# A change to a kernel

A Trainium2 kernel in Tile. Each change is traced through the code before it is run; then its result is given, and at the end why.

## The inputs

From the reference program:

~~~python
D_MODEL = 2048
BATCH = 1
SEQ = 512
DEPTH = 1
N_HEADS = 8
HEAD_DIM = 64
V_DIM = 2 * HEAD_DIM
ATTN_WIDTH = N_HEADS * V_DIM
Q_BLOCK = 128
CONV_CH = 1024
CONV_K = 31
D_FF = 5632
FFN_CONV_K = 3
PLE_DIM = 256
EPS = 1e-6
LN_EPS = 1e-5
Q_COLS = N_HEADS * 2 * HEAD_DIM
K_COLS = N_HEADS * 2 * HEAD_DIM
V_COLS = N_HEADS * V_DIM
GLU_COLS = 2 * CONV_CH
GATE_COLS = 2 * D_MODEL
IN_COLS = Q_COLS + K_COLS + V_COLS + GLU_COLS + GATE_COLS
kernel_name = "hybrid_diffattn_conformer_convffn_block"
_first_inputs = setup_inputs
~~~

The reference program's inputs, by name, type and shape:

~~~text
x: float32 [1, 512, 2048]
p: float32 [1, 1, 512, 256]
g_mix: float32 [1, 2048]
w_in: float32 [1, 2048, 9216]
lam_q1: float32 [1, 64]
lam_k1: float32 [1, 64]
lam_q2: float32 [1, 64]
lam_k2: float32 [1, 64]
g_subln: float32 [1, 128]
w_attn_br: float32 [1, 1024, 2048]
conv_w: float32 [1, 31, 1024]
conv_b: float32 [1, 1024]
ln_g: float32 [1, 1024]
ln_b: float32 [1, 1024]
w_conv_br: float32 [1, 1024, 2048]
w_o: float32 [1, 2048, 2048]
g_ffn: float32 [1, 2048]
w_up: float32 [1, 2048, 11264]
ffn_conv_w: float32 [1, 3, 11264]
ffn_conv_b: float32 [1, 11264]
w_down: float32 [1, 5632, 2048]
g_ple: float32 [1, 2048]
w_ple_gate: float32 [1, 2048, 2048]
w_ple_proj: float32 [1, 256, 2048]
g_final: float32 [2048]
~~~

## The kernel

This version passes the check below. Parts that the changes do not touch are left out, as marked.

~~~python
from contextlib import ExitStack
import numpy as np
import concourse.bacc as bacc
import concourse.bass as bass
import concourse.tile as tile
from concourse import mybir
from concourse.bass_utils import run_bass_kernel_spmd
from concourse.masks import make_identity
F32 = mybir.dt.float32
F32R = mybir.dt.float32r
AF = mybir.ActivationFunctionType
ALU = mybir.AluOpType
AX = mybir.AxisListType
P = 128
S = 512
D = 2048
KD = D // P
NH = 8
CC = 1024
KC = CC // P
CK = 31
DFF = 5632
KF = DFF // P
PLE = 256
EPS = 1e-6
LN_EPS = 1e-5
LAM_INIT = 0.8 - 0.6
AHEAD, LP, LA = 16.0, 2, 4
OUTS = [[2 * g, 2 * g + 1, 2 * g + 8, 2 * g + 9] for g in range(4)]
PARTS = [12, 12, 10, 10]
H = S // 2
LEFT, RIGHT = slice(0, H), slice(H, S)
ORDER = [1, 2, 6, 5, 7, 3, 4]
ALL, TOK_A, TOK_B = slice(0, S), slice(0, 256), slice(256, S)
CB = 6
KEPT = 5
WARM = 8
OUT = [2, 4, 4, 4, 2]
SLOTS = 78
RAWS = 8
C_GFFN, C_GPLE, C_GFIN = 0, 16, 32
C_CW = 48
C_CB = C_CW + KC * CK
C_LG = C_CB + KC
C_LB = C_LG + KC
C_FW = C_LB + KC
C_FB = C_FW + 2 * KF * 3
C_GS = C_FB + 2 * KF
C_LAM = C_GS + 1
NPAR = C_LAM + 256
class Group:
    def __init__(self, w, rhs, evict, tok=False, before=None, ns=ALL, keep=None):
        self.ns = ns
        self.w, self.rhs, self.evict, self.tok, self.before = w, rhs, evict, tok, before
        self.n = w.shape[0]
        self.nm = w.shape[3] // P
        self.keep = keep
class Pair:
    n = 7
    def __init__(self, w, rhs, evict, before=None, after=None):
        self.w, self.rhs, self.evict, self.before, self.after = w, rhs, evict, before, after
        self.kh = w.shape[2]
        self.raw, self.cut, self.ps, self.c = {}, {}, {}, {}
class Kernel:
    def __init__(self, tc, ctx, t):
        self.tc, self.nc, self.t = tc, tc.nc, t
        pool = lambda name, bufs, **k: ctx.enter_context(tc.tile_pool(name=name, bufs=bufs, **k))
        self.const = pool("const", 1)
        self.slots = pool("slots", SLOTS)
        self.wraw = pool("wraw", RAWS)
        self.whi = pool("whi", 3)
        self.wlo = pool("wlo", 3)
        self.small = pool("small", 4)
        self.mm = pool("mm", 5, space=bass.MemoryType.PSUM)
        self.aux = pool("aux", 3, space=bass.MemoryType.PSUM)
        self.dram = pool("dram", 1, space=bass.MemoryType.DRAM)
        self.bg = []
    def A(self, dt=F32):
        return self.slots.tile([P, S], dt, tag="a", name="a")
    def X(self):
        return self.aux.tile([P, S], F32, tag="x", name="x")
    def sm(self, n=4, tag="s"):
        return self.small.tile([P, n], F32, tag=tag + str(n), name="sm")
    def D(self, name):
        return self.dram.tile([P, S], F32, tag=name, name=name)
    def load(self, out, in_):
        self.tc.keep_in_program_order(self.nc.sync.dma_start(out=out, in_=in_))
    def add_bg(self, gen, rate=1):
        self.bg.append((gen, rate))
        return gen
    def pump(self):
        for item in list(self.bg):
            gen, rate = item
            for _ in range(rate):
                try:
                    next(gen)
                except StopIteration:
                    self.bg.remove(item)
                    break
    def drain(self, gen):
        for item in list(self.bg):
            if item[0] is gen:
                for _ in gen:
                    pass
                if item in self.bg:
                    self.bg.remove(item)
    def split(self, src, scale=None):
        nc = self.nc
        hi, lo = self.A(F32R), self.A(F32R)
        if scale is None:
            nc.scalar.activation(hi, src, AF.Copy)
            nc.vector.tensor_tensor(lo, src, hi.bitcast(F32), op=ALU.subtract)
        else:
            nc.scalar.activation(hi, src, AF.Copy, scale=scale)
            nc.vector.scalar_tensor_tensor(lo, src, scale, hi.bitcast(F32), op0=ALU.mult, op1=ALU.subtract)
        return hi, lo
    def operands(self, T, q, b1, b2):
        nc = self.nc
        def put(p, src, sign=1.0):
            t = T[p][q] = self.A(F32R)
            if sign == 1.0:
                nc.scalar.activation(t[:, LEFT], src, AF.Copy)
                nc.vector.tensor_tensor(t[:, RIGHT], src, t.bitcast(F32)[:, LEFT], op=ALU.subtract)
            else:
                nc.scalar.activation(t[:, LEFT], src, AF.Copy, scale=sign)
                nc.vector.scalar_tensor_tensor(t[:, RIGHT], src, sign, t.bitcast(F32)[:, LEFT], op0=ALU.mult, op1=ALU.subtract)
        u, v = self.A(), self.A()
        nc.gpsimd.tensor_tensor(u[:, LEFT], b1[:, LEFT], b1[:, RIGHT], op=ALU.subtract)
        nc.gpsimd.tensor_tensor(v[:, LEFT], u[:, LEFT], b2[:, RIGHT], op=ALU.add)
        nc.gpsimd.tensor_tensor(u[:, RIGHT], b2[:, RIGHT], b1[:, RIGHT], op=ALU.subtract)
        nc.gpsimd.tensor_tensor(v[:, RIGHT], v[:, LEFT], b2[:, LEFT], op=ALU.subtract)
        put(1, b1[:, LEFT])
        yield
        put(2, b2[:, LEFT])
        yield
        put(6, v[:, LEFT], -1.0)
        yield
        put(5, u[:, LEFT])
        yield
        put(7, u[:, RIGHT])
        yield
        put(3, b2[:, RIGHT])
        yield
        put(4, v[:, RIGHT])
        yield
    def ones_times(self, parts):
        ps = self.X()
        for n, x in enumerate(parts):
            ins = self.nc.tensor.matmul(ps, lhsT=self.onesr, rhs=x, start=n == 0, stop=n == 1)
            if n == 0:
                self.tc.keep_in_program_order(ins)
        return ps
    def colsum(self, acc):
        nc = self.nc
        parts = self.split(acc)
        yield from self.rest(2)
        ps, d, ss = self.ones_times(parts), self.A(), self.sm()
        for j in range(4):
            nc.vector.tensor_tensor(d[:, j * P:(j + 1) * P], ps[:, j * P:(j + 1) * P], self.ident, op=ALU.mult)
        nc.vector.tensor_reduce(ss, d.rearrange("p (a b) -> p a b", a=4), axis=AX.X, op=ALU.add)
        return ss
    def rest(self, n):
        for _ in range(n):
            yield
    def colsum_now(self, acc, js):
        nc = self.nc
        ps = self.X()
        for n, j in enumerate(js):
            nc.tensor.matmul(ps[:, n:n + 1], lhsT=acc[:, j * P:(j + 1) * P], rhs=self.ones[:, 0:1], start=True, stop=True)
        return ps[:, 0:len(js)]
    def rsqrt(self, ss, scale, eps, n=4):
        nc = self.nc
        v, r, a, r2 = (self.sm(n) for _ in range(4))
        nc.vector.tensor_scalar(v, ss, scale, eps, op0=ALU.mult, op1=ALU.add)
        nc.gpsimd.tensor_tensor(r, v, self.mhalf[:, :n], op=ALU.pow)
        nc.vector.scalar_tensor_tensor(a, v, -0.5, r, op0=ALU.mult, op1=ALU.mult)
        nc.vector.tensor_tensor(a, a, r, op=ALU.mult)
        nc.vector.scalar_tensor_tensor(r2, a, 1.5, r, op0=ALU.add, op1=ALU.mult)
        return r2
    def diag(self, r, n):
        nc = self.nc
        d = self.A()
        for j in range(n):
            nc.vector.tensor_scalar(d[:, j * P:(j + 1) * P], self.ident, r[:, j:j + 1], None, op0=ALU.mult)
        return d
    def bcast(self, r, n=4):
        parts = self.split(self.diag(r, 4))
        yield from self.rest(n)
        b = self.A()
        self.nc.scalar.activation(b, self.ones_times(parts), AF.Copy)
        return b
    def bcast_now(self, r, n):
        d, ps = self.diag(r, n), self.X()
        self.nc.tensor.matmul(ps[:, :n * P], lhsT=self.ones, rhs=d[:, :n * P], start=True, stop=True)
        return ps
    def square_add(self, src, acc):
        nc = self.nc
        if acc is None:
            acc = self.A()
            nc.scalar.activation(acc, src, AF.Square)
        else:
            q = self.A()
            nc.scalar.activation(q, src, AF.Square)
            nc.vector.tensor_tensor(acc, acc, q, op=ALU.add)
        return acc
    def run(self, groups):
        nc = self.nc
        chunks = [(g, c) for g in groups for c in range(g.n)]
        raws, preps, tiles = {}, {}, {}
        begun = set()
        work = [g.kh * 0.347 if isinstance(g, Pair) else 1.36 * g.nm for g, _ in chunks]
        def cut(hi, lo, w):
            nc.scalar.activation(hi, w, AF.Copy)
            nc.vector.tensor_tensor(lo, w, hi.bitcast(F32), op=ALU.subtract)
        def dma(i, kks=(slice(0, 2),)):
            if i < len(chunks):
                g, c = chunks[i]
                if isinstance(g, Pair):
                    for h in {0: (0,), 1: (1,), 2: (2, 3)}.get(c, ()):
                        g.raw[h] = self.wraw.tile([P, g.kh, P], F32, tag="w", name="wraw")
                        self.load(out=g.raw[h], in_=g.w[h])
                    return
                if i not in raws:
                    raws[i] = self.wraw.tile([P, 2, S], F32, tag="w", name="wraw")
                for kk in kks:
                    self.load(out=raws[i][:, kk, :g.nm * P], in_=g.w[c][:, kk])
        def loads(i):
            t, j = 0.0, i + 1
            while j < len(chunks) and t < AHEAD and j < i + 7:
                if j not in begun:
                    begun.add(j)
                    dma(j)
                t += work[j]
                j += 1
        def sums(i):
            if i >= len(chunks) or not isinstance(chunks[i][0], Pair):
                return
            g, c = chunks[i]
            add = lambda o, x, y: nc.gpsimd.tensor_tensor(o, x, y, op=ALU.add)
            if c == 2:
                a11, a21, a22 = g.raw[0], g.raw[2], g.raw[3]
                s1 = g.raw[4] = self.wraw.tile([P, g.kh, P], F32, tag="w", name="wraw")
                add(s1, a21, a22)
                add(a21, a21, a11)
                add(a11, a11, s1)
            elif c == 5:
                add(g.raw[1], g.raw[1], g.raw[0])
        def prep(i, kks=(slice(0, 2),)):
            if i >= len(chunks):
                return
            g, c = chunks[i]
            if isinstance(g, Pair):
                hi = self.whi.tile([P, g.kh, P], F32R, tag="w", name="whi")
                lo = self.wlo.tile([P, g.kh, P], F32R, tag="w", name="wlo")
                cut(hi, lo, g.raw[{1: 0, 2: 1, 6: 0, 5: 4, 7: 2, 3: 1, 4: 3}[ORDER[c]]])
                g.cut[c] = hi, lo
                return
            raw = raws[i]
            n = g.nm * P
            if g.keep is not None and c < KEPT:
                preps[i] = [self.A(F32R) for _ in range(2)], [self.A(F32R) for _ in range(2)]
                for hi, lo, w in zip(*preps[i], (raw[:, 0], raw[:, 1])):
                    cut(hi, lo, w)
                return
            if i not in preps:
                tiles[i] = (self.whi.tile([P, 2, S], F32R, tag="w", name="whi"),
                            self.wlo.tile([P, 2, S], F32R, tag="w", name="wlo"))
                preps[i] = [[x[:, kk] for kk in range(2)] for x in tiles[i]]
            hi, lo = tiles[i]
            for kk in kks:
                cut(hi[:, kk, :n], lo[:, kk, :n], raw[:, kk, :n])
        loadx = self.start(dma, prep)
        begun.update(range(3))
        for i, (g, c) in enumerate(chunks):
            for _ in range(2):
                next(loadx, None)
            loads(i)
            prep(i + LP)
            sums(i + LA)
            raws.pop(i, None)
            tiles.pop(i, None)
            if c == 0 and g.before:
                g.before()
            if isinstance(g, Pair):
                self.pair_step(g, c)
                self.pump()
                continue
            if c == 0:
                g.ps = [self.mm.tile([P, S], F32, tag="m", name="m") for _ in range(g.nm)]
            wh, wl = preps.pop(i)
            if g.keep is not None:
                g.keep.append((wh, wl))
            for kk in range(2):
                k = 2 * c + kk
# ... lines 295 to 301 left out
        for m in range(g.nm):
            g.ps[m] = self.mm.tile([P, S], F32, tag="m", name="m")
# ... lines 304 to 307 left out
                    self.pump()
            g.evict(m, g.ps[m])
    def pair_step(self, g, c):
        nc, p = self.nc, ORDER[c]
        name = {1: "b", 6: "b", 7: "b", 4: "b", 2: "a", 5: "c", 3: "c"}[p]
        new = name not in g.ps
        if new:
            g.ps[name] = self.mm.tile([P, S], F32, tag="m", name="m")
        ps = g.ps[name]
        hi, lo = g.cut.pop(c)
        for k in range(g.kh):
            t = g.rhs(p, k)
            nc.tensor.matmul(ps, lhsT=hi[:, k], rhs=t, start=new and k == 0, stop=False, skip_group_check=True)
            nc.tensor.matmul(ps[:, LEFT], lhsT=lo[:, k], rhs=t[:, LEFT], start=False, stop=k == g.kh - 1, skip_group_check=True)
        if p in (1, 6, 5, 4):
            x = g.c[p] = self.A()
            nc.scalar.activation(x, ps, AF.Copy)
        elif p == 2:
            nc.vector.tensor_tensor(g.c[1], ps, g.c[1], op=ALU.add)
        elif p == 7:
            nc.vector.tensor_tensor(g.c[5], ps, g.c[5], op=ALU.add)
        else:
            nc.vector.tensor_tensor(g.c[6], ps, g.c[6], op=ALU.add)
        if p == 4:
            g.evict(g.c[1], g.c[6], g.c[4], g.c[5])
        if g.after:
            g.after(c)
    def products(self, g, m, k, wh, wl, first, last):
        nc = self.nc
        xh, xl = g.rhs(k)
        ms = slice(m * P, (m + 1) * P)
        if g.tok:
            a = ((xh[:, ms], wh), (xh[:, ms], wl), (xl[:, ms], wh))
        else:
            a = ((wh[:, ms], xh[:, g.ns]), (wh[:, ms], xl[:, g.ns]), (wl[:, ms], xh[:, g.ns]))
        out = g.ps[m] if g.tok else g.ps[m][:, :g.ns.stop - g.ns.start]
        for n, (l, r) in enumerate(a):
            nc.tensor.matmul(out, lhsT=l, rhs=r, start=first and n == 0, stop=last and n == 2)
    def start(self, dma, prep):
        nc, t = self.nc, self.t
        gm = self.const.tile([P, KD], F32, name="gm")
        nc.scalar.dma_start(out=gm, in_=t["g_mix"])
        warm = self.const.tile([P, 1], F32, name="warm")
        nc.vector.memset(warm, 0.0)
        nc.scalar.activation(warm, warm, AF.Exp)
        z, ps = self.A(F32R), self.X()
        nc.vector.memset(z.bitcast(F32), 0.0)
        for _ in range(WARM):
            nc.tensor.matmul(ps, lhsT=z[:, :P], rhs=z, start=True, stop=True)
        self.xs, xr = [], []
        def load(k):
            xr.append(self.A())
            self.load(out=xr[k], in_=t["xT"][:, k, :])
            self.xs.append(self.split(xr[k], gm[:, k:k + 1]))
        def rest():
            for k in range(4, KD):
                load(k)
                yield
        for kk in range(2):
            load(kk)
            dma(0, [kk])
            prep(0, [kk])
        for k in range(2, 4):
            load(k)
        for i in range(1, 3):
            dma(i)
            if i < LP:
                prep(i)
        self.ident = self.const.tile([P, P], F32, name="ident")
        make_identity(nc, self.ident)
        self.ones = self.const.tile([P, P], F32, name="ones")
        nc.gpsimd.memset(self.ones, 1.0)
        self.onesr = self.const.tile([P, P], F32R, name="onesr")
        nc.vector.tensor_copy(self.onesr, self.ones)
        self.mhalf = self.const.tile([P, 4], F32, name="mhalf")
        nc.gpsimd.memset(self.mhalf, -0.5)
        self.par = self.const.tile([P, NPAR], F32, name="par")
        def stats():
            acc = None
            for k in range(KD):
                while len(xr) <= k:
                    yield
                if k == 8:
                    self.constants()
                acc = self.square_add(xr[k], acc)
                xr[k] = None
                if k < 6 or k % 2:
                    yield
            ss = yield from self.colsum(acc)
            self.r1 = self.rsqrt(ss, 1.0 / D, EPS)
            self.rb1 = yield from self.bcast(self.r1)
        self.g_stats = self.add_bg(stats())
        return rest()
    def constants(self):
        nc, t = self.nc, self.t
        self.load(out=self.par, in_=t["par"])
        self.dist = self.const.tile([P, S], F32, name="dist")
        nc.gpsimd.iota(self.dist, pattern=[[-1, S]], base=384, channel_multiplier=1, allow_small_or_imprecise_dtypes=True)
        nc.gpsimd.affine_select(out=self.dist, in_=self.dist, pattern=[[-1, S]], compare_op=ALU.is_ge, fill=1e37, base=384, channel_multiplier=1)
        lp, ls = self.const.tile([P, 128], F32, name="lamp"), self.sm(2)
        for c in range(2):
            o = C_LAM + 128 * c
            nc.vector.tensor_tensor(lp[:, 64 * c:64 * c + 64], self.par[:, o:o + 64], self.par[:, o + 64:o + 128], op=ALU.mult)
        nc.vector.tensor_reduce(ls, lp.rearrange("p (a b) -> p a b", a=2), axis=AX.X, op=ALU.add)
        le = self.sm(2)
        nc.scalar.activation(le, ls, AF.Exp)
        self.nlam = self.const.tile([P, 1], F32, name="nlam")
        nc.vector.tensor_tensor(self.nlam, le[:, 1:2], le[:, 0:1], op=ALU.subtract)
        nc.vector.tensor_scalar(self.nlam, self.nlam, -LAM_INIT, None, op0=ALU.add)
        self.gsub = self.const.tile([P, 1], F32, name="gsub")
        nc.vector.tensor_scalar(self.gsub, self.col(C_GS), 1.0 - LAM_INIT, None, op0=ALU.mult)
    def col(self, c):
        return self.par[:, c:c + 1]
    def attention(self):
        nc = self.nc
        units = [(h, i) for h in range(NH) for i in range(4)]
        live = {}
# ... lines 425 to 449 left out
        def transposes(h, i):
            a = live.pop((h, i))
            w = (i + 1) * P
            ps, at = self.X(), self.A()
            for b in range(i + 1):
                nc.tensor.transpose(out=ps[:, b * P:(b + 1) * P], in_=a[:, b * P:(b + 1) * P], identity=self.ident)
            nc.scalar.activation(at[:, :w], ps[:, :w], AF.Copy)
            live[h, i] = at
        def values(h, i):
            at = live.pop((h, i))
            ps = self.X()
            hv = slice((h % 4) * P, (h % 4 + 1) * P)
            for b in range(i + 1):
                nc.tensor.matmul(ps[:, :P], lhsT=at[:, b * P:(b + 1) * P], rhs=self.v[h // 4][b][:, hv], start=b == 0, stop=b == i)
            _, ss, o = live[h]
            oi = o[:, i * P:(i + 1) * P]
            nc.scalar.activation(oi, ps[:, :P], AF.Copy)
            sq = self.small.tile([P, P], F32, tag="sq", name="sq")
            nc.scalar.activation(sq, oi, AF.Square, accum_out=ss[:, i:i + 1])
        def finish(h):
            _, ss, o = live.pop(h)
            r = self.rsqrt(ss, 1.0 / P, EPS)
            for i in range(4):
                oi = o[:, i * P:(i + 1) * P]
                nc.vector.tensor_scalar(oi, oi, r[:, i:i + 1], None, op0=ALU.mult)
            yield
            ps, of = self.X(), self.A()
            for i in range(4):
                nc.tensor.transpose(out=ps[:, i * P:(i + 1) * P], in_=o[:, i * P:(i + 1) * P], identity=self.ident)
            nc.scalar.activation(of, ps, AF.Copy, scale=self.gsub)
            self.os[h] = self.split(of)
# ... lines 481 to 535 left out
        rb = yield from self.bcast(self.rsqrt(ss, 1.0 / CC, LN_EPS), CB)
# ... lines 537 to 547 left out
    def build(self):
        nc, t = self.nc, self.t
        wi = t["w_in"]
        groups = []
        self.q, self.k, self.v = {}, {}, {}
        self.os, self.us, self.cs = {}, {}, {}
        rhs_x = lambda k: self.xs[k]
        def ev_v(half):
            def f(ps):
                vs = [self.A() for _ in ps]
                if half == 0:
                    for v, p in zip(vs, ps):
                        nc.scalar.activation(v, p, AF.Copy)
                else:
                    scale_v(vs, ps)
                self.v[half] = vs
            return f
        def scale_v(vs, src):
            for tb in range(4):
                nc.vector.tensor_scalar(vs[tb], src[tb], self.r1[:, tb:tb + 1], None, op0=ALU.mult)
        def scaled(ps, rb):
            a = self.A()
            nc.vector.tensor_tensor(a, ps, rb, op=ALU.mult)
            return a
        def ev_qk(h0):
            def f(ps):
                if h0 == 0:
                    self.drain(self.g_stats)
                    scale_v(self.v[0], self.v[0])
                z = [scaled(p, self.rb1) for p in ps]
                self.add_bg(heads(h0, z))
            return f
# ... lines 580 to 609 left out
        def ev_glu(i):
            def f(ps):
                z = [scaled(p, self.rb1) for p in (ps[2], ps[3], ps[0], ps[1])]
                for j in range(2):
                    nc.scalar.activation(z[j], z[j], AF.Sigmoid)
                    nc.vector.tensor_tensor(z[2 + j], z[2 + j], z[j], op=ALU.mult)
                    self.us[2 * i + j] = z[2 + j]
            return f
# ... lines 618 to 620 left out
        def ev_gate(dst, mg):
            def f(ps):
                for m in range(4):
                    z = scaled(ps[m], self.rb1)
                    nc.scalar.activation(z, z, AF.Sigmoid)
                    dst[4 * mg + m] = z
            return f
        def ev_attn(mg):
            def f(ps):
                for m in range(4):
                    z = ga[4 * mg + m]
                    nc.vector.tensor_tensor(z, ps[m], z, op=ALU.mult)
            return f
        ms = {}
        def ev_conv(mg):
            def chain(zs):
                for m, z in zs:
                    nc.vector.tensor_tensor(z, z, ga.pop(m), op=ALU.add)
                    ms[m] = self.split(z)
                    yield
            def f(ps):
                zs = []
                for m in range(4):
                    z = gc.pop(4 * mg + m)
                    nc.vector.tensor_tensor(z, ps[m], z, op=ALU.mult)
                    zs.append((4 * mg + m, z))
                self.chain(chain(zs))
            return f
        self.chains = []
        for mg in range(4):
            groups.append(Group(wi[10 + mg], rhs_x, ev_gate(ga, mg)))
        for mg in range(4):
            groups.append(Group(t["w_attn"][mg], lambda k: self.os[k], ev_attn(mg),
                                before=(lambda: self.drain(self.g_attn)) if mg == 0 else None))
        for mg in range(4):
            groups.append(Group(wi[14 + mg], rhs_x, ev_gate(gc, mg)))
        def before_conv():
            self.drain(self.g_conv)
            self.xs = None
        for mg in range(4):
            groups.append(Group(t["w_conv"][mg], lambda k: self.cs[k], ev_conv(mg), before=before_conv if mg == 0 else None))
        x1d, T2 = {}, {p: {} for p in ORDER}
        self.x1 = {}
        xr = {}
        later = []
        def load_res(mg):
            def f():
                if mg == 0:
                    self.finish_chains()
                for m in OUTS[mg]:
                    xr[m] = self.A()
                    self.load(out=xr[m], in_=t["xT"][:, m, :])
                if mg == 3:
                    load_p()
            return f
        def ev_res(mg):
            def chain():
                h = {}
                for m in OUTS[mg]:
                    self.nacc = self.square_add(xr[m], self.nacc)
                    h[m] = self.A()
                    nc.scalar.activation(h[m], xr[m], AF.Copy, scale=self.col(C_GFFN + m))
                    x1d[m] = self.D(f"x1d{m}")
                    self.load(out=x1d[m], in_=xr[m])
                    yield
                for q in OUTS[mg][:2]:
                    ops = self.operands(T2, q, h[q], h[q + 8])
                    if mg < 2:
                        yield from ops
                    else:
                        later.append(ops)
            def f(ps):
                for m, p in zip(OUTS[mg], ps):
                    nc.vector.tensor_tensor(xr[m], p, xr[m], op=ALU.add)
                self.chain(chain())
            return f
        def scales():
            yield from stats("rb2")()
            self.nrb2 = self.A()
            nc.scalar.activation(self.nrb2, self.rb2, AF.Copy, scale=-1.0)
        self.nacc = None
        def stats(name):
            def f():
                ss = yield from self.colsum(self.nacc)
                self.nacc = None
                b = yield from self.bcast(self.rsqrt(ss, 1.0 / D, EPS))
                setattr(self, name, b)
            return f
        for mg in range(4):
            groups.append(Group(t["w_o"][mg], lambda k: ms[k], ev_res(mg), before=load_res(mg)))
        ps_, pjd = [], {}
        def load_p():
            for k in range(2):
                a = self.A()
                self.load(out=a, in_=t["pT"][:, k, :])
                ps_.append(self.split(a))
        def ev_proj(mg):
            def f(ps):
                if mg == 0:
                    self.finish_chains()
                    self.chain(scales())
                for m in range(4):
                    z = self.A()
                    if m % 2:
                        nc.scalar.activation(z, ps[m], AF.Copy)
                    else:
                        nc.vector.tensor_copy(z, ps[m])
                    pjd[4 * mg + m] = self.D(f"pjd{4 * mg + m}")
                    self.load(out=pjd[4 * mg + m], in_=z)
                for ops in later:
                    next(ops, None)
                    next(ops, None)
            return f
        for mg in range(4):
            groups.append(Group(t["w_proj"][mg], lambda k: ps_[k], ev_proj(mg)))
        hid = {}
        def fold(c, eng):
            eng.tensor_tensor(c[:, LEFT], c[:, LEFT], c[:, RIGHT], op=ALU.add)
        def first_up():
            for ops in later:
                for _ in ops:
                    pass
        def ev_up(j):
            def chain(c11, c12, c21, c22):
                ys = []
                for l, r, rb, ch in ((c11, c12, self.rb2, j), (c21, c22, self.nrb2, KF + j)):
                    u, y = self.A(), self.A()
                    nc.vector.tensor_tensor(u[:, LEFT], l[:, LEFT], l[:, RIGHT], op=ALU.add)
                    nc.vector.tensor_tensor(u[:, RIGHT], r[:, LEFT], r[:, RIGHT], op=ALU.add)
                    nc.gpsimd.tensor_tensor(u, u, rb, op=ALU.mult)
                    yield
                    w = C_FW + 3 * ch
                    nc.scalar.activation(y, u, AF.Identity, scale=self.col(w + 2), bias=self.col(C_FB + ch))
                    for s in (1, 2):
                        nc.vector.scalar_tensor_tensor(y[:, s:], u[:, :S - s], self.col(w + 2 - s), y[:, s:], op0=ALU.mult, op1=ALU.add)
                    ys.append(y)
                    yield
                yg, yv = ys
                nc.scalar.activation(yg, yg, AF.Silu)
                nc.vector.tensor_tensor(yg, yg, yv, op=ALU.mult)
                hid[j] = self.D(f"hid{j}")
                self.load(out=hid[j], in_=yg)
                yield
            def f(*c):
                self.finish_chains()
                self.chain(chain(*c))
            return f
        Tp = [{p: {} for p in ORDER} for _ in PARTS]
        F0 = [sum(PARTS[:i]) for i in range(len(PARTS))]
        builders = [None] * len(PARTS)
        def builder(pi):
            n = PARTS[pi] // 2
            b = {}
            def fetch(q):
                if q < n:
                    for f in (F0[pi] + q, F0[pi] + n + q):
                        b[f] = self.A()
                        self.load(out=b[f], in_=hid[f])
            fetch(0)
            yield
            for q in range(n):
                fetch(q + 1)
                for _ in self.operands(Tp[pi], q, b[F0[pi] + q], b[F0[pi] + n + q]):
                    pass
                yield
        def begin(pi):
            def f():
                builders[pi] = builder(pi)
                next(builders[pi], None)
                next(builders[pi], None)
            return f
        def build(pi):
            def f(c):
                if c < 6:
                    next(builders[pi], None)
            return f
        def ready(pi, mg):
            def f():
                if mg == 0:
                    for _ in builders[pi]:
                        pass
                if pi == 0:
                    for m in (2 * mg, 2 * mg + 1):
                        self.x1[m] = self.A()
                        self.load(out=self.x1[m], in_=x1d[m])
                if pi + 1 < len(PARTS) and mg == 7:
                    begin(pi + 1)()
            return f
        for j in range(KF):
            last = j == KF - 1
            groups.append(Pair(t["w_up"][j], lambda p, k: T2[p][k], ev_up(j),
                               before=first_up if j == 0 else begin(0) if last else None,
                               after=build(0) if last else None))
        def ev_down(pi, mg):
            def chain(c11, c12, c21, c22):
                for c in (c11, c12, c21, c22):
                    fold(c, nc.vector)
                yield
                for m, l, r, op in ((2 * mg, c11, c12, ALU.add), (2 * mg + 1, c21, c22, ALU.subtract)):
                    x = self.x1[m]
                    for half, c in ((LEFT, l), (RIGHT, r)):
                        nc.gpsimd.tensor_tensor(x[:, half], x[:, half], c[:, LEFT], op=op)
                    yield
            def f(*c):
                self.finish_chains()
                self.chain(chain(*c))
            return f
        for pi, n in enumerate(PARTS):
            for mg in range(8):
                last = pi + 1 < len(PARTS) and mg == 7
                groups.append(Pair(t[f"w_down{pi}"][mg], lambda p, k, pi=pi: Tp[pi][p][k], ev_down(pi, mg),
                                   before=ready(pi, mg), after=build(pi + 1) if last else None))
        h2, pj = {}, {}
        def split_x1():
            for k in range(KD):
                if k == KD - 2:
                    self.finish_chains()
                h2[k] = self.split(self.x1[k], self.col(C_GPLE + k))
                self.nacc = self.square_add(self.x1[k], self.nacc)
                if k % 2:
                    yield
            yield from stats("rb3")()
        def begin_gate():
            self.g_split = self.add_bg(split_x1())
            next(self.g_split)
            next(self.g_split)
        def load_pj(mg):
            def f():
                if mg == 0:
                    begin_gate()
                for m in range(4 * mg, 4 * mg + 4):
                    pj[m] = self.A()
                    self.load(out=pj[m], in_=pjd[m])
            return f
        def ev_gate2(m0, ns=ALL):
            def chain(zs):
                for m, z in zs:
                    z = z[:, ns]
                    x = self.x1[m][:, ns]
                    nc.scalar.activation(z, z, AF.Sigmoid)
                    nc.vector.tensor_tensor(z, z, pj[m][:, ns], op=ALU.mult)
                    nc.vector.tensor_tensor(z, z, x, op=ALU.add)
                    if m == 0:
                        self.nacc = self.A()
                        nc.scalar.activation(self.nacc, z, AF.Square)
                    else:
                        q = self.A()[:, ns]
                        nc.scalar.activation(q, z, AF.Square)
                        nc.vector.tensor_tensor(self.nacc[:, ns], self.nacc[:, ns], q, op=ALU.add)
                    nc.scalar.activation(x, z, AF.Copy, scale=self.col(C_GFIN + m))
                    yield
                if m == KD - 1:
                    yield from final(ns)
            def f(ps):
                if m0 == 0:
                    self.drain(self.g_split)
                zs = []
                for m, p in enumerate(ps):
                    z = self.A()
                    nc.vector.tensor_tensor(z[:, ns], p[:, :ns.stop - ns.start], self.rb3[:, ns], op=ALU.mult)
                    zs.append((m0 + m, z))
                self.chain(chain(zs))
            return f
        def final(ns):
            js = range(ns.start // P, ns.stop // P)
            n = ns.stop - ns.start
            r = self.rsqrt(self.colsum_now(self.nacc, js), 1.0 / D, EPS, len(js))
            rb = self.bcast_now(r, len(js))
            yield
            m = 0
            for w in OUT:
                o = self.wraw.tile([P, 4, 256], F32, tag="w", name="o")
                for x in range(w):
                    nc.vector.tensor_tensor(o[:, x], rb[:, :n], self.x1[m + x][:, ns], op=ALU.mult)
                nc.sync.dma_start(out=t["out"][m:m + w, :, ns].rearrange("m p n -> p m n"), in_=o[:, :w])
                m += w
                yield
        kept = []
        for mg in range(4):
            groups.append(Group(t["w_gate"][mg], lambda k: h2[k], ev_gate2(4 * mg, TOK_A if mg == 3 else ALL),
                                ns=TOK_A if mg == 3 else ALL, keep=kept if mg == 3 else None, before=load_pj(mg)))
        self.again = Group(t["w_gate"][3], lambda k: h2[k], lambda m, ps: ev_gate2(12 + m, TOK_B)([ps]), ns=TOK_B, keep=kept)
        self.again.ps = {}
        self.g_attn = self.add_bg(self.attention())
        self.g_conv = self.add_bg(self.conv(), 3)
        self.run(groups)
        self.finish_chains()
    def chain(self, gen):
        self.chains.append(self.add_bg(gen, 2))
    def finish_chains(self):
        for c in self.chains:
            self.drain(c)
        self.chains = []
def _chunks(w):
    k, m = w.shape
    return np.ascontiguousarray(w.reshape(k // 256, 2, P, m // S, S).transpose(3, 0, 2, 1, 4))
def _cols(v):
    return v.reshape(-1, v.shape[-1] // P, P).transpose(2, 1, 0).reshape(P, -1)
def kernel(x, p, g_mix, w_in, lam_q1, lam_k1, lam_q2, lam_k2, g_subln, w_attn_br, conv_w, conv_b, ln_g, ln_b, w_conv_br,
           w_o, g_ffn, w_up, ffn_conv_w, ffn_conv_b, w_down, g_ple, w_ple_gate, w_ple_proj, g_final):
    wi = w_in[0]
    q, k, v, glu, gates = wi[:, :1024], wi[:, 1024:2048], wi[:, 2048:3072], wi[:, 3072:5120], wi[:, 5120:]
    cols = []
    for kind, a in (("v", 0), ("qk", 0), ("qk", 2), ("v", 512), ("qk", 4), ("qk", 6)):
        if kind == "v":
            cols.append(v[:, a:a + 512])
        else:
            cols += [q[:, a * P:(a + 2) * P], k[:, a * P:(a + 2) * P]]
    for i in range(4):
        cols += [glu[:, 256 * i:256 * i + 256], glu[:, 1024 + 256 * i:1024 + 256 * i + 256]]
    cols.append(gates)
    o_cols = np.concatenate([np.arange(P * m, P * m + P) for g in OUTS for m in g])
    up = w_up[0].reshape(2, KD // 2, P, 2, KF, P).transpose(4, 3, 0, 2, 1, 5).reshape(KF, 4, P, KD // 2, P)
    down, f0 = {}, 0
    for pi, n in enumerate(PARTS):
        w = w_down[0][f0 * P:(f0 + n) * P].reshape(2, n // 2, P, KD // 2, 2, P)
        down[f"w_down{pi}"] = w.transpose(3, 4, 0, 2, 1, 5).reshape(KD // 2, 4, P, n // 2, P)
        f0 += n
    lam = np.concatenate([lam_q1[0], lam_k1[0], lam_q2[0], lam_k2[0]])
    par = np.concatenate([_cols(g_ffn[0]), _cols(g_ple[0]), _cols(g_final), _cols(conv_w[0]), _cols(conv_b[0]),
                          _cols(ln_g[0]), _cols(ln_b[0]), _cols(ffn_conv_w[0]), _cols(ffn_conv_b[0]), _cols(g_subln[0]),
                          np.broadcast_to(lam, (P, 256))], axis=1)
    arrays = {
        "xT": x[0].T.reshape(KD, P, S).transpose(1, 0, 2),
        "pT": p[0, 0].T.reshape(PLE // P, P, S).transpose(1, 0, 2),
        "g_mix": _cols(g_mix[0]),
        "par": par,
        "w_in": _chunks(np.concatenate(cols, axis=1)),
        "w_attn": _chunks(w_attn_br[0]),
        "w_conv": _chunks(w_conv_br[0]),
        "w_o": _chunks(w_o[0][:, o_cols]),
        "w_up": up,
        **down,
        "w_gate": _chunks(w_ple_gate[0]),
        "w_proj": _chunks(w_ple_proj[0]),
    }
    arrays = {n: np.ascontiguousarray(a) for n, a in arrays.items()}
    nc = bacc.Bacc("TRN2", target_bir_lowering=False, num_devices=1, dynamic_dma_scratch_size=1024)
    t = {n: nc.dram_tensor(n, a.shape, F32, kind="ExternalInput").ap() for n, a in arrays.items()}
    t["out"] = nc.dram_tensor("out", (KD, P, S), F32, kind="ExternalOutput").ap()
    with tile.TileContext(nc) as tc, ExitStack() as ctx:
        Kernel(tc, ctx, t).build()
    r = run_bass_kernel_spmd(nc, [arrays], core_ids=[0])
    o = r.results[0]["out"]
    return np.ascontiguousarray(o.reshape(D, S).T).reshape(1, S, D)
~~~

## The check

Each version is built for the chip and then run in the instruction-level simulator with its race detector on. The run must end, and the outputs must be finite and agree with the reference within bounds. A version can fail by a data race, a semaphore race, a deadlock, NaN or inf, wrong values, a read of memory that it has not written, or a refusal by the build. The simulator fills memory that was never written with NaN and refuses most reads of bytes that still belong to an earlier tile. Tile gives a tile its slot at its first write; tiles of one tag take their slots in the order in which the code first writes them, while other ready work may be reordered; a deadlock over slots is found when the kernel is built.

## Change 1, to the kernel above

~~~diff
--- before.py
+++ after.py
@@ -25,19 +25,20 @@
 EPS = 1e-6
 LN_EPS = 1e-5
 LAM_INIT = 0.8 - 0.6
-AHEAD, LP, LA = 16.0, 2, 4
+AHEAD = 16.0
 OUTS = [[2 * g, 2 * g + 1, 2 * g + 8, 2 * g + 9] for g in range(4)]
-PARTS = [12, 12, 10, 10]
+PARTS = [12, 12, 12, 8]
 H = S // 2
 LEFT, RIGHT = slice(0, H), slice(H, S)
-ORDER = [1, 2, 6, 5, 7, 3, 4]
+ORDER = [1, 5, 6, 2, 7, 3, 4]
+CUTS = [5, 1, 2, 6, 7, 3, 4]
 ALL, TOK_A, TOK_B = slice(0, S), slice(0, 256), slice(256, S)
 CB = 6
 KEPT = 5
 WARM = 8
 OUT = [2, 4, 4, 4, 2]
-SLOTS = 78
-RAWS = 8
+SLOTS = 75
+RAWS = 7
 C_GFFN, C_GPLE, C_GFIN = 0, 16, 32
 C_CW = 48
 C_CB = C_CW + KC * CK
@@ -68,8 +69,8 @@
         self.const = pool("const", 1)
         self.slots = pool("slots", SLOTS)
         self.wraw = pool("wraw", RAWS)
-        self.whi = pool("whi", 3)
-        self.wlo = pool("wlo", 3)
+        self.whi = pool("whi", 4)
+        self.wlo = pool("wlo", 4)
         self.small = pool("small", 4)
         self.mm = pool("mm", 5, space=bass.MemoryType.PSUM)
         self.aux = pool("aux", 3, space=bass.MemoryType.PSUM)
@@ -125,10 +126,10 @@
                 nc.scalar.activation(t[:, LEFT], src, AF.Copy, scale=sign)
                 nc.vector.scalar_tensor_tensor(t[:, RIGHT], src, sign, t.bitcast(F32)[:, LEFT], op0=ALU.mult, op1=ALU.subtract)
         u, v = self.A(), self.A()
-        nc.gpsimd.tensor_tensor(u[:, LEFT], b1[:, LEFT], b1[:, RIGHT], op=ALU.subtract)
-        nc.gpsimd.tensor_tensor(v[:, LEFT], u[:, LEFT], b2[:, RIGHT], op=ALU.add)
-        nc.gpsimd.tensor_tensor(u[:, RIGHT], b2[:, RIGHT], b1[:, RIGHT], op=ALU.subtract)
-        nc.gpsimd.tensor_tensor(v[:, RIGHT], v[:, LEFT], b2[:, LEFT], op=ALU.subtract)
+        nc.vector.tensor_tensor(u[:, LEFT], b1[:, LEFT], b1[:, RIGHT], op=ALU.subtract)
+        nc.vector.tensor_tensor(v[:, LEFT], u[:, LEFT], b2[:, RIGHT], op=ALU.add)
+        nc.vector.tensor_tensor(u[:, RIGHT], b2[:, RIGHT], b1[:, RIGHT], op=ALU.subtract)
+        nc.vector.tensor_tensor(v[:, RIGHT], v[:, LEFT], b2[:, LEFT], op=ALU.subtract)
         put(1, b1[:, LEFT])
         yield
         put(2, b2[:, LEFT])
@@ -207,7 +208,7 @@
         nc = self.nc
         chunks = [(g, c) for g in groups for c in range(g.n)]
         raws, preps, tiles = {}, {}, {}
-        begun = set()
+        begun, new = set(), []
         work = [g.kh * 0.347 if isinstance(g, Pair) else 1.36 * g.nm for g, _ in chunks]
         def cut(hi, lo, w):
             nc.scalar.activation(hi, w, AF.Copy)
@@ -216,7 +217,8 @@
             if i < len(chunks):
                 g, c = chunks[i]
                 if isinstance(g, Pair):
-                    for h in {0: (0,), 1: (1,), 2: (2, 3)}.get(c, ()):
+                    h = {5: 2, 1: 0, 2: 1, 4: 3}.get(CUTS[c])
+                    if h is not None:
                         g.raw[h] = self.wraw.tile([P, g.kh, P], F32, tag="w", name="wraw")
                         self.load(out=g.raw[h], in_=g.w[h])
                     return
@@ -229,22 +231,18 @@
             while j < len(chunks) and t < AHEAD and j < i + 7:
                 if j not in begun:
                     begun.add(j)
+                    new.append(j)
                     dma(j)
                 t += work[j]
                 j += 1
-        def sums(i):
-            if i >= len(chunks) or not isinstance(chunks[i][0], Pair):
-                return
-            g, c = chunks[i]
-            add = lambda o, x, y: nc.gpsimd.tensor_tensor(o, x, y, op=ALU.add)
-            if c == 2:
-                a11, a21, a22 = g.raw[0], g.raw[2], g.raw[3]
-                s1 = g.raw[4] = self.wraw.tile([P, g.kh, P], F32, tag="w", name="wraw")
-                add(s1, a21, a22)
-                add(a21, a21, a11)
-                add(a11, a11, s1)
-            elif c == 5:
-                add(g.raw[1], g.raw[1], g.raw[0])
+        def add(g, to, h):
+            nc.gpsimd.dma_start(out=g.raw[to], in_=g.w[h], accum_op=ALU.add)
+        firsts = []
+        def sums():
+            for g in firsts:
+                add(g, 2, 3)
+            firsts[:] = [chunks[j][0] for j in new if isinstance(chunks[j][0], Pair) and chunks[j][1] == 0]
+            new.clear()
         def prep(i, kks=(slice(0, 2),)):
             if i >= len(chunks):
                 return
@@ -252,8 +250,11 @@
             if isinstance(g, Pair):
                 hi = self.whi.tile([P, g.kh, P], F32R, tag="w", name="whi")
                 lo = self.wlo.tile([P, g.kh, P], F32R, tag="w", name="wlo")
-                cut(hi, lo, g.raw[{1: 0, 2: 1, 6: 0, 5: 4, 7: 2, 3: 1, 4: 3}[ORDER[c]]])
-                g.cut[c] = hi, lo
+                p = CUTS[c]
+                cut(hi, lo, g.raw[{5: 2, 6: 2, 3: 2, 1: 0, 7: 0, 2: 1, 4: 3}[p]])
+                g.cut[p] = hi, lo
+                if p in (5, 1, 6):
+                    add(g, *{5: (2, 0), 1: (0, 2), 6: (2, 1)}[p])
                 return
             raw = raws[i]
             n = g.nm * P
@@ -271,12 +272,15 @@
                 cut(hi[:, kk, :n], lo[:, kk, :n], raw[:, kk, :n])
         loadx = self.start(dma, prep)
         begun.update(range(3))
+        cuts = 1
         for i, (g, c) in enumerate(chunks):
             for _ in range(2):
                 next(loadx, None)
             loads(i)
-            prep(i + LP)
-            sums(i + LA)
+            while cuts < min(i + (3 if isinstance(g, Pair) else 2), len(chunks) - 1):
+                cuts += 1
+                prep(cuts)
+            sums()
             raws.pop(i, None)
             tiles.pop(i, None)
             if c == 0 and g.before:
@@ -314,7 +318,7 @@
         if new:
             g.ps[name] = self.mm.tile([P, S], F32, tag="m", name="m")
         ps = g.ps[name]
-        hi, lo = g.cut.pop(c)
+        hi, lo = g.cut.pop(p)
         for k in range(g.kh):
             t = g.rhs(p, k)
             nc.tensor.matmul(ps, lhsT=hi[:, k], rhs=t, start=new and k == 0, stop=False, skip_group_check=True)
@@ -371,7 +375,7 @@
             load(k)
         for i in range(1, 3):
             dma(i)
-            if i < LP:
+            if i < 2:
                 prep(i)
         self.ident = self.const.tile([P, P], F32, name="ident")
         make_identity(nc, self.ident)
@@ -747,7 +751,7 @@
                     u, y = self.A(), self.A()
                     nc.vector.tensor_tensor(u[:, LEFT], l[:, LEFT], l[:, RIGHT], op=ALU.add)
                     nc.vector.tensor_tensor(u[:, RIGHT], r[:, LEFT], r[:, RIGHT], op=ALU.add)
-                    nc.gpsimd.tensor_tensor(u, u, rb, op=ALU.mult)
+                    nc.vector.tensor_tensor(u, u, rb, op=ALU.mult)
                     yield
                     w = C_FW + 3 * ch
                     nc.scalar.activation(y, u, AF.Identity, scale=self.col(w + 2), bias=self.col(C_FB + ch))
@@ -765,76 +769,48 @@
                 self.finish_chains()
                 self.chain(chain(*c))
             return f
-        Tp = [{p: {} for p in ORDER} for _ in PARTS]
         F0 = [sum(PARTS[:i]) for i in range(len(PARTS))]
-        builders = [None] * len(PARTS)
-        def builder(pi):
-            n = PARTS[pi] // 2
-            b = {}
-            def fetch(q):
-                if q < n:
-                    for f in (F0[pi] + q, F0[pi] + n + q):
-                        b[f] = self.A()
-                        self.load(out=b[f], in_=hid[f])
-            fetch(0)
-            yield
-            for q in range(n):
-                fetch(q + 1)
-                for _ in self.operands(Tp[pi], q, b[F0[pi] + q], b[F0[pi] + n + q]):
-                    pass
+        hs = {}
+        def fetch(pi):
+            raw = {}
+            for f in range(F0[pi], F0[pi] + PARTS[pi] + 2):
+                if f < F0[pi] + PARTS[pi]:
+                    raw[f] = self.A()
+                    self.load(out=raw[f], in_=hid[f])
+                if f - 2 >= F0[pi]:
+                    hs[f - 2] = self.split(raw.pop(f - 2))
                 yield
-        def begin(pi):
-            def f():
-                builders[pi] = builder(pi)
-                next(builders[pi], None)
-                next(builders[pi], None)
-            return f
-        def build(pi):
-            def f(c):
-                if c < 6:
-                    next(builders[pi], None)
-            return f
+        for j in range(KF):
+            groups.append(Pair(t["w_up"][j], lambda p, k: T2[p][k], ev_up(j), before=first_up if j == 0 else None))
+        builders = {}
         def ready(pi, mg):
             def f():
                 if mg == 0:
+                    if pi == 0:
+                        self.finish_chains()
+                        builders[0] = fetch(0)
                     for _ in builders[pi]:
                         pass
                 if pi == 0:
-                    for m in (2 * mg, 2 * mg + 1):
+                    for m in range(4 * mg, 4 * mg + 4):
                         self.x1[m] = self.A()
                         self.load(out=self.x1[m], in_=x1d[m])
-                if pi + 1 < len(PARTS) and mg == 7:
-                    begin(pi + 1)()
-            return f
-        for j in range(KF):
-            last = j == KF - 1
-            groups.append(Pair(t["w_up"][j], lambda p, k: T2[p][k], ev_up(j),
-                               before=first_up if j == 0 else begin(0) if last else None,
-                               after=build(0) if last else None))
-        def ev_down(pi, mg):
-            def chain(c11, c12, c21, c22):
-                for c in (c11, c12, c21, c22):
-                    fold(c, nc.vector)
-                yield
-                for m, l, r, op in ((2 * mg, c11, c12, ALU.add), (2 * mg + 1, c21, c22, ALU.subtract)):
-                    x = self.x1[m]
-                    for half, c in ((LEFT, l), (RIGHT, r)):
-                        nc.gpsimd.tensor_tensor(x[:, half], x[:, half], c[:, LEFT], op=op)
-                    yield
-            def f(*c):
-                self.finish_chains()
-                self.chain(chain(*c))
+                if mg == 1 and pi + 1 < len(PARTS):
+                    builders[pi + 1] = self.add_bg(fetch(pi + 1))
+            return f
+        def ev_down(mg):
+            def f(ps):
+                for m in range(4):
+                    z = self.x1[4 * mg + m]
+                    nc.vector.tensor_tensor(z, ps[m], z, op=ALU.add)
             return f
         for pi, n in enumerate(PARTS):
-            for mg in range(8):
-                last = pi + 1 < len(PARTS) and mg == 7
-                groups.append(Pair(t[f"w_down{pi}"][mg], lambda p, k, pi=pi: Tp[pi][p][k], ev_down(pi, mg),
-                                   before=ready(pi, mg), after=build(pi + 1) if last else None))
+            for mg in range(4):
+                groups.append(Group(t["w_down"][mg][F0[pi] // 2:(F0[pi] + n) // 2], lambda k, pi=pi: hs[F0[pi] + k],
+                                    ev_down(mg), before=ready(pi, mg)))
         h2, pj = {}, {}
         def split_x1():
             for k in range(KD):
-                if k == KD - 2:
-                    self.finish_chains()
                 h2[k] = self.split(self.x1[k], self.col(C_GPLE + k))
                 self.nacc = self.square_add(self.x1[k], self.nacc)
                 if k % 2:
@@ -931,11 +907,6 @@
     cols.append(gates)
     o_cols = np.concatenate([np.arange(P * m, P * m + P) for g in OUTS for m in g])
     up = w_up[0].reshape(2, KD // 2, P, 2, KF, P).transpose(4, 3, 0, 2, 1, 5).reshape(KF, 4, P, KD // 2, P)
-    down, f0 = {}, 0
-    for pi, n in enumerate(PARTS):
-        w = w_down[0][f0 * P:(f0 + n) * P].reshape(2, n // 2, P, KD // 2, 2, P)
-        down[f"w_down{pi}"] = w.transpose(3, 4, 0, 2, 1, 5).reshape(KD // 2, 4, P, n // 2, P)
-        f0 += n
     lam = np.concatenate([lam_q1[0], lam_k1[0], lam_q2[0], lam_k2[0]])
     par = np.concatenate([_cols(g_ffn[0]), _cols(g_ple[0]), _cols(g_final), _cols(conv_w[0]), _cols(conv_b[0]),
                           _cols(ln_g[0]), _cols(ln_b[0]), _cols(ffn_conv_w[0]), _cols(ffn_conv_b[0]), _cols(g_subln[0]),
@@ -950,12 +921,12 @@
         "w_conv": _chunks(w_conv_br[0]),
         "w_o": _chunks(w_o[0][:, o_cols]),
         "w_up": up,
-        **down,
+        "w_down": _chunks(w_down[0]),
         "w_gate": _chunks(w_ple_gate[0]),
         "w_proj": _chunks(w_ple_proj[0]),
     }
     arrays = {n: np.ascontiguousarray(a) for n, a in arrays.items()}
-    nc = bacc.Bacc("TRN2", target_bir_lowering=False, num_devices=1, dynamic_dma_scratch_size=1024)
+    nc = bacc.Bacc("TRN2", target_bir_lowering=False, num_devices=1, dynamic_dma_scratch_size=2048)
     t = {n: nc.dram_tensor(n, a.shape, F32, kind="ExternalInput").ap() for n, a in arrays.items()}
     t["out"] = nc.dram_tensor("out", (KD, P, S), F32, kind="ExternalOutput").ap()
     with tile.TileContext(nc) as tc, ExitStack() as ctx:
~~~

### Trace

1. Inventory, in diff order.
- Constants: `LP`/`LA` go, `PARTS` becomes [12,12,12,8], `ORDER` changes, `CUTS` is new, `SLOTS` 78→75, `RAWS` 8→7.
- Pools: `whi`/`wlo` 3→4 bufs.
- `operands`: four [128,256] ops move from gpsimd to vector.
- `run`: `new` is added; `dma` picks one raw per chunk by `CUTS`; the `sums` tensor ops become accumulating gpsimd DMAs; `prep` reads raws 2,0,1,2,0,2,3; a `cuts` counter drives it.
- `pair_step` pops by p. `start` uses `i < 2`.
- `ev_up`: one multiply moves to vector.
- The down projection becomes plain Groups over `hs`, with `w_down` chunked on the host. `split_x1` loses `finish_chains`. Scratch goes 1024→2048.

2. Does the new `ORDER` keep the product algebra? P1 opens "b" and `c[1]`. P5 opens "c" and `c[5]`. P6 makes b = P1+P6 in `c[6]`. P2 adds to `c[1]`, and P7 adds b to `c[5]`. P3 makes c = P5+P3 and adds it to `c[6]`. P4 closes b into `c[4]`. Every `g.c[...]` is written before it is read, so this holds.

3. Do the raws carry the right sums? raw2 = A21, and +w[3] gives S1 for cut 5. +w[0] gives S1+A11 for cut 6, and +w[1] gives the P3 operand. raw0 = A11 for cut 1, and +w[2] gives A11+A21 for cut 7. raw1 and raw3 are plain. The algebra is right if `add(g, 2, 3)` precedes cut 5. The accumulates are fp32, issued from gpsimd as the Trainium skill's DMA page requires for accumulation. That page also warns that another access must wait for the accumulate's semaphore; Tile orders these accesses on the same raw tile in program order. What remains is program order itself.

4. Steady-state pair, first chunk j. `loads` at i=j-6 begins j (5 × 2.776 = 13.88 < 16). `firsts` is set there, the add comes at j-5, and the cut comes at j-3 (`i + 3`). This is in order.

5. First pair, after the four one-chunk `w_proj` groups at a..a+3, with the pair at a+4. Group work is 1.36·4 = 5.44. At i=a, t reaches 16.32 after a+3, so a+4 is not begun. At i=a+1, a+4 is reached with t = 10.88 and is begun; `sums()` only stores it in `firsts`. At i=a+2 the target is i+2 = a+4, so `prep(a+4)` cuts raw2 first, and the `sums()` that issues `add(g, 2, 3)` follows. Cut 5 of `w_up[0]` therefore holds A21 without A22. P5 enters C12 and C22 of j=0, so `hid[0]` gets finite wrong values. Cuts 6 and 3 still come out right, because the late add lands before them.

6. Are cuts available to each step? Step c needs `CUTS` index at most c+1, and prep reaches i+3. At step 0 the live cuts are 5,1,2,6, which is four. At step 1, P1's tile is free for cut 7. At step 2, 5's tile is free for cut 3. At step 3, 6's tile is free for cut 4. Four bufs suffice. The last index is bounded by `len(chunks) - 1`.

7. Raws: around c=1 raws 2,0,3 and the next 2' are live. At c=2, 2,3,2',0' are. At c=3, 3,2',0',1' are. That is under 7. Where pairs end, raws 2,0,3 and one group chunk at c=1 give 4.

8. Space: slots −6 KiB, wraw −4, whi and wlo +8, scratch +1. The net is a decrease, so nothing new overflows.

9. Down phase: Group n = 12/2 = 6, 6, 6, 4 chunks, 22 in all, matching 5632/256. `hs[F0+k]` for k < PARTS is written by `fetch` before its group, since `for _ in builders[pi]` exhausts it. x1 is loaded by 4·mg. Slots: 16 x1 + 24 current hs + 24 next + 3 raw = 67 ≤ 75. `split_x1` reads x1 after the evictions, which write directly with no chain, so the lost `finish_chains` guarded nothing that still exists.

10. Does 75 slots hold at the last gate group? At mg=3 the "a" tiles first written and still needed are these:
- `h2`: 16 × 2 = 32, read again by `self.again` for TOK_B.
- `x1`: 16, read in `final`.
- `kept`: 5 chunks × 4 = 20, read until the last m of `again`.
- `pj[12..15]`: 4.
- `rb3`: 1, and `nacc`: 1.

The total is 74. The TOK_A eviction then writes four z tiles before its chain.

11. The old value: 74+4 = 78, exactly the old `SLOTS`. The chain also needs `q`, a 79th. Does that contradict the passing code? The four z writes release the four "m" PSUM tiles. With the fifth buffer, `again` can run m=0..3, since those matmuls read only h2 and weights and are ready work. That ends the last reads of h2 and kept, and frees 52 slots for q. So 78 works.

12. With 75: z0 takes slot 75 and frees one PSUM tile. `again` m=0 uses the fifth buffer and m=1 uses the freed one. m=2 needs the tile z1 would release, but z1 has no slot. z0 cannot release: its chain writes `q` before the last read of z (`nc.scalar.activation(x, z, AF.Copy, ...)`), and q's first write comes after z1..z3 in tag order. h2 and kept wait for `again` m=3, pj waits for the chain, and x1, nacc and rb3 wait for `final`. At least z0..z2 are needed, that is 77 slots.

13. Can whi/wlo at 4 relieve it? `KEPT` stays 5, so chunks 0..4 still go to `self.A(F32R)`. Chunks 5..7 hold three of the four whi/wlo bufs; the fourth serves nothing here. Some lines of `run` are left out, but the printed `for m in range(g.nm)` with its per-m PSUM tile and `g.evict(m, g.ps[m])` fixes the shape used above.

14. Moving elementwise ops from gpsimd to vector keeps operands in SBUF and legal. `u` multiplied in place by `rb` has matching elements.

15. Weighing: the slot cycle at the final gate (77 needed, 75 given) would be found when the kernel is built, before any value is compared. The missing A22 in the first up pair would give wrong values if the build got through. The forecast is a deadlock over slots, with wrong values as the fault behind it.

Verdict before the run: it deadlocks (chance of passing: 4 in 100).

### Result

The version deadlocked.

~~~text
DeadlockException: Deadlock detected!
Tile a_21947 (needed by I-21948, InstTensorTensor from kernel.py::856) is waiting for a slot of tag 'a' (without tag= or offset=, a tile's tag is its name) of pool 'slots' (bufs=75); all of that tag's slots are held by a_17690, a_17692, a_17694, a_17696, a_17886, a_17888, a_17890, a_17892, a_18110, a_18112, a_18114, a_18116, a_18342, a_18344, a_18346, a_18348, a_20682, a_20683, a_20688, a_20689, a_20695, a_20696, a_20702, a_20703, a_20745, a_20746, a_20752, a_20753, a_20789, a_20790, a_20796, a_20797, a_20833, a_20834, a_20840, a_20841, a_20877, a_20878, a_20884, a_20885, a_20921, a_20922, a_2 [cut]
Tile m_22133 (needed by I-22134, InstMatmult from kernel.py::349) is waiting for a slot of tag 'm' (without tag= or offset=, a tile's tag is its name) of pool 'mm' (bufs=5); all of that tag's slots are held by m_21700, m_21701, m_21702, m_21967, m_22075.
If the tiles on a line above must be live at the same time, raise bufs= for their tag or give some of them another tag.
  line 932, in kernel: with tile.TileContext(nc) as tc, ExitStack() as ctx:
~~~

## Trying a fix

Steps 10 to 12 found it: `a_21947`, needed at line 856, is an eviction's z refused by tag `a` (bufs=75, list cut), while `m_22133` at line 349 is `again` starved of `mm`. `KEPT = 4` supplies four slots, using the spare whi/wlo pair. Step 5's late add moves too.

~~~diff
--- before.py
+++ after.py
@@ -35,5 +35,5 @@
 ALL, TOK_A, TOK_B = slice(0, S), slice(0, 256), slice(256, S)
 CB = 6
-KEPT = 5
+KEPT = 4
 WARM = 8
 OUT = [2, 4, 4, 4, 2]
@@ -278,8 +278,8 @@
                 next(loadx, None)
             loads(i)
+            sums()
             while cuts < min(i + (3 if isinstance(g, Pair) else 2), len(chunks) - 1):
                 cuts += 1
                 prep(cuts)
-            sums()
             raws.pop(i, None)
             tiles.pop(i, None)
~~~

The final gate holds 70 lasting slots; four z and one q make exactly 75. Chunks 4 to 7 fill all four bufs of whi and wlo, and no later chunk needs one. With `sums()` first, the A22 add at a+2 precedes cut 5. Space is unchanged. The risks are zero slack, the pump order in left-out lines, and the accumulating DMAs, whose values no run has yet checked. A pass is more likely than not. Chance of passing: 80 in 100.

The patched version passed the check.

The run confirms the patched version as a whole, accumulating DMAs included, in the simulator and not on a chip. It does not show `KEPT = 4` or the moved `sums()` alone, so wrong values without that move stay unproven. The patch cures the fault and keeps the change's design. It gives up one kept chunk and the spare `whi` and `wlo` buffers at the last gate. No other printed place needs mending. The try's "zero slack" is too strict: by step 12's reckoning the 70 lasting tiles and z0 to z2 need 73 slots before `again` can finish, and 75 is what all four z tiles and one `q` take if nothing comes free.

## Why change 1 failed

The deciding fact is the count: the 74 lasting tiles and z0 fill all 75 slots, and z0 stays live until its chain has a slot for `q`; besides, tiles of one tag are first written in the order of the code, which the stated check gives. A later `q` therefore cannot take a slot ahead of the eviction's waiting z tiles. Before the change, 78 slots covered the 74 lasting tiles and all four z tiles, so every `m` bank of the eviction came free and `again` could finish.

The second fault, read from the code, follows the order that Tile keeps on one tile: a cut written ahead of an add reads the bytes without it. Before the change, `sums(i + LA)` with `LA` of 4 ran ahead of `prep(i + LP)` with `LP` of 2.

On a chip. The build stops while the instructions are being ordered, so no program exists and nothing reaches a chip.

The trace in hindsight. The cause was reached, and steps 10 to 12 decided it. The steps leaned on the left-out lines of `run` for the shape of the second pass; the `m` tiles held in the message agree with it. One detail of step 12 is wrong: `rb3` does not wait for `final`, which never reads it, but for the evictions of `again`. It stays live either way, so the count stands. The split of the 74 tiles is counted from code.

Step 5's second fault follows from the code but was never run, since the build stopped first. The patched version lacks it, as `sums()` now comes before the loop that calls `prep(cuts)`, and the first up pair is begun one iteration before its cut.

To carry over. When a change lowers a pool's slot count, add up the tiles live where two passes share kept operands, including each eviction tile that must be written before a PSUM bank returns, and compare that with the new count. Recheck the kept-chunk constant with it.
